# A change to a kernel

A Trainium2 kernel in raw Bass for eight cores. Each change is traced through the code before it is run; then its result is given, and at the end why.

## The inputs

From the reference program:

~~~python
D_MODEL = 1024
BATCH = 1
SEQ = 2048
DEPTH = 1
CHUNK = 64
Q_BLOCK = 128
EPS = 1e-6
FOX_HEADS = 8
FOX_HD = 64
FOX_W = FOX_HEADS * FOX_HD
MLA_HEADS = 8
MLA_NOPE = 64
MLA_ROPE = 32
MLA_V = 64
Q_LORA = 256
KV_LORA = 128
ROPE_THETA = 10000.0
MLA_W = MLA_HEADS * MLA_V
MIX_W = FOX_W + MLA_W
IN_SIZES = (FOX_W, FOX_W, FOX_W, FOX_HEADS, Q_LORA, KV_LORA, MLA_ROPE)
IN_COLS = int(sum(IN_SIZES))
IN_SPLITS = [int(s) for s in np.cumsum(IN_SIZES)[:-1]]
D_FF = 4 * D_MODEL
kernel_name = "hymba_fox_mla_sqrelu_block"
_drawn_inputs = setup_inputs
def setup_inputs(seed: int = 0) -> dict:
    key = jax.random.key(seed)
    ks = jax.random.split(key, 16)
    L = DEPTH
    def w(k, shape, fan_in):
        return jax.random.normal(k, shape, jnp.float32) * fan_in ** -0.5
    def gain(k, shape):
        return 1.0 + 0.05 * jax.random.normal(k, shape, jnp.float32)
    return {
        "x": jax.random.normal(ks[0], (BATCH, SEQ, D_MODEL), jnp.float32),
        "g_mix": gain(ks[1], (L, D_MODEL)),
        "w_in": w(ks[2], (L, D_MODEL, IN_COLS), D_MODEL),
        "b_f": 3.0 + 0.5 * jax.random.normal(ks[3], (L, FOX_HEADS), jnp.float32),
        "g_q": gain(ks[4], (L, Q_LORA)),
        "w_q_up": w(ks[5], (L, Q_LORA, MLA_HEADS * (MLA_NOPE + MLA_ROPE)), Q_LORA),
        "g_kv": gain(ks[6], (L, KV_LORA)),
        "w_kv_up": w(ks[7], (L, KV_LORA, MLA_HEADS * (MLA_NOPE + MLA_V)), KV_LORA),
        "w_o": w(ks[8], (L, MIX_W, D_MODEL), MIX_W),
        "g_mlp": gain(ks[9], (L, D_MODEL)),
        "w_ff1": w(ks[10], (L, D_MODEL, D_FF), D_MODEL),
        "w_ff2": w(ks[11], (L, D_FF, D_MODEL), D_FF),
        "g_final": gain(ks[12], (D_MODEL,)),
    }
def setup_inputs(seed=0):
    import zlib
    import numpy as np
    out = dict(_drawn_inputs(seed))
    spreads = {}
    factors = {'g_mix': 2.825, 'g_q': 8.0, 'g_kv': 8.0, 'g_mlp': 4.827}
    for name, (base, spread) in spreads.items():
        noise = np.random.default_rng([zlib.crc32(name.encode()), seed]).standard_normal(out[name].shape)
        drawn = base * np.exp(spread * noise) if base else spread * noise
        out[name] = __import__('jax').numpy.asarray(drawn.astype(out[name].dtype))
    for name, factor in factors.items():
        out[name] = (out[name] * factor).astype(out[name].dtype)
    return out
~~~

## The kernel

This version passes the check below. Parts that the changes do not touch are left out, as marked.

~~~python
from contextlib import ExitStack
from dataclasses import dataclass
from typing import Any
import numpy as np
import concourse.bass as bass
from concourse import mybir
F32 = mybir.dt.float32
F32R = mybir.dt.float32r
BF16 = mybir.dt.bfloat16
ALU = mybir.AluOpType
ACT = mybir.ActivationFunctionType
AX_X = mybir.AxisListType.X
CORES = 8
P = 128
SEQ, D_MODEL, D_FF = 2048, 1024, 4096
HEADS, HD = 8, 64
ROPE = 32
MLA_K = HD + ROPE
CHUNK = 64
# ... lines 20 to 22 left out
KC = D_MODEL // P
OWN = SEQ // CORES
BT = 256
BLOCKS = 1 + SEQ // BT
KT = SEQ // P
STEP = P // CORES
HALF = 512
# ... lines 30 to 57 left out
def cols(i, size):
    return slice(i * size, (i + 1) * size)
# ... lines 60 to 96 left out
def project(nc, ctx, block, io, keep, feat, v_dram, aug, fixed):
    sb, sem = makers(nc, ctx, "p")
    QTR = 4
# ... lines 100 to 136 left out
    gains, lat_gains = sb("gains", [P, KC]), sb("lat_gains", [P, 3])
    ones, junk = sb("ones", [P, P]), raw_rest[:, 2 * W_HEADS + 4 * BT:2 * W_HEADS + 4 * BT + P]
    ident, trig_q = keep["ident"], keep["trig_q"]
# ... lines 140 to 149 left out
    nq, ql_n = sums_home[:, 0:4, :], sb("ql_n", [P, 2, OWN])
# ... lines 151 to 172 left out
    def rope_raw(r):
        first = 4 * (r // 2) + r % 2
        return keep["q_raw"][2 * ROPE:3 * ROPE, first:first + 3:2, :]
# ... lines 176 to 182 left out
    def acts(n, c, tokens=slice(0, BT)):
        return act_hi[:, n % 2, c, tokens], act_lo[:, n % 2, c, tokens]
    def weights(c, first, width):
        return wk_hi[:, c, first:first + width], wk_lo[:, c, first:first + width]
    def v_part(n, t, c):
        return product(v_ps[t][:, :, :].rearrange("p a c -> p (a c)"), acts(n, c, cols(t, P)), wv[c], c == 0, c == KC - 1)
    def values(n, t):
        return nc.scalar.activation(v_stage[t], by_head(v_ps[t]), ACT.Identity, scale=rstd_t[:, n, t:t + 1]
# ... lines 191 to 195 left out
    def _(sp):
# ... lines 197 to 217 left out
        sp.dma_start(gains[:, :], io["gain_mix"]).then_inc(gains_landed, 16)
        consts = [(fixed, io["fixed_rows"]), (ident[:, :], io["ident"]), (trig_q[:, :], io["trig_q"]),
# ... lines 220 to 260 left out
    def _(pool):
        def add(out, a, b):
            return nc.gpsimd.tensor_tensor(out, a, b, ALU.add)
        def add_squares(n):
            first = QTR * n
            pool.wait_ge(squared, first + 2)
            if n > 0:
                pool.wait_ge(summed, first)
            add(lanes[:, :, :], square[:, 0], square[:, 1]).then_inc(summed, 1)
            for q in range(2, QTR):
                pool.wait_ge(squared, first + q + 1)
                pool.wait_ge(summed, first + q - 1)
                add(lanes[:, :, :], lanes[:, :, :], square[:, q % 2]).then_inc(summed, 1)
            pool.wait_ge(summed, first + QTR - 1)
# ... lines 275 to 289 left out
    def _(act):
# ... lines 291 to 300 left out
        def high_weight(i):
# ... lines 302 to 308 left out
            else:
                if i == 2 * KC - SHARED:
                    act.wait_ge(q_chunk_done, KC)
                nc.scalar.activation(wv[i - KC][0], w_raw[i % RAW][:, W_KEYS:W_KV], ACT.Identity,
                                     scale=gains[:, i - KC:i - KC + 1])
                dst, width = wk_hi[:, i - KC, :], W_KEYS
            c = i % KC
            nc.scalar.activation(dst, w_raw[i % RAW][:, 0:width], ACT.Identity, scale=gains[:, c:c + 1]
# ... lines 317 to 338 left out
        def gates(n):
# ... lines 340 to 344 left out
            steps = ((gate_z, gate[rows, n % 2, :], ACT.Identity, 1.0, bias[rows, :]),
# ... lines 346 to 348 left out
            for k, (dst, src, func, scale, add) in enumerate(steps):
                op = nc.scalar.activation(dst[rows, :], src, func, scale=scale, bias=add)
# ... lines 351 to 396 left out
    def _(dve):
# ... lines 398 to 406 left out
        def low_weight(i):
# ... lines 408 to 411 left out
            else:
                hi, lo, width = wk_hi[:, c, :], wk_lo[:, c, :], W_KEYS
                nc.vector.scalar_tensor_tensor(wv[c][1], w_raw[i % RAW][:, W_KEYS:W_KV], gains[:, c:c + 1],
                                               wv[c][0].bitcast(F32), ALU.mult, ALU.subtract)
            nc.vector.scalar_tensor_tensor(lo, w_raw[i % RAW][:, 0:width], gains[:, c:c + 1], hi.bitcast(F32),
# ... lines 417 to 442 left out
        def by_token(n):
            if n == 1:
                dve.wait_ge(const_landed, 16 * 7)
            for t in range(2):
                op = nc.vector.tensor_tensor_reduce(junk[:, :], rstd[:, n % 2, cols(t, P)], ident[:, :], 1.0, 0.0,
# ... lines 448 to 484 left out
        def rotate(r):
            b, odd = divmod(r, 2)
# ... lines 487 to 595 left out
    def _(pe):
        def k_part(n, m, c, shared=False):
            return product(k_ps[m // 2][:, m % 2, :], weights(c, COL_K + m * P, P), acts(n, c),
                           c == 0 and not (shared and m % 2), c == KC - 1, shared)
        def lm_part(n, i, c, shared=False):
            out = lm_ps[:, 0, :] if i == 0 else lm_ps[0:MISC, 1, :]
            w = weights(c, COL_LAT, KV_LORA) if i == 0 else weights(c, COL_MISC, MISC)
            return product(out, w, acts(n, c), c == 0 and not (shared and i), c == KC - 1, shared)
# ... lines 604 to 630 left out
        for c in range(KC):
            pe.wait_ge(w_ready, c + 1)
            pe.wait_ge(x_ready, c // XC + 1)
            for m in range(W_Q // P):
                last = product(q_ps[m // 2][:, m % 2, :], [w[c % Q_SLOTS][:, cols(m, P)] for w in wq], acts(0, c),
# ... lines 636 to 712 left out
UNIT = 4
UNITS = KT // UNIT
MAX_CHUNKS = [(1, 0, None), (1, 1, None), (1, 2, 0), (1, 3, HALF), (0, 0, 0), (0, 1, HALF)]
def fox(nc, ctx, block, io, keep, p, feat, v_dram, aug, fixed):
    sb, sem = makers(nc, ctx, "f")
    NU = HEADS * UNITS
# ... lines 719 to 737 left out
    PAIR = HALF // OWN
    def of_head(q, h):
        return q[:, h // PAIR, cols(h % PAIR, OWN)]
    def of_heads(q, first, count):
        return q[:, first // PAIR:(first + count) // PAIR, :]
# ... lines 743 to 754 left out
    mask, ident, ident_b = keep["fox_mask"], keep["ident"], keep["ident_b"]
# ... lines 756 to 773 left out
    before = [("max", 0, k) for k in range(6)] + [("row", 0, 0)]
    beside = {(h, u): [] for h in range(HEADS) for u in range(UNITS)}
    for h in range(HEADS):
        if 0 < h < HEADS - 1:
            beside[h, 0] += [("max", h + 1, k) for k in range(3, 6)]
            beside[h, 1] += [("row", h + 1, 0)]
        elif h == 0:
            beside[0, 0] += [("max", 1, k) for k in range(6)]
            beside[0, 1] += [("row", 1, 0)]
        lat_max = [("lat_max", h, k) for k in range(6)]
        if h + 1 < HEADS:
            beside[h, 1] += lat_max[:3]
            beside[h, 2] += lat_max[3:] + [("lat_turn", h, 0)]
        else:
            beside[h, 0] += lat_max[:3]
            beside[h, 1] += lat_max[3:]
            beside[h, 2] += [("lat_turn", h, 0)]
        if h + 2 < HEADS:
            beside[h, 3] += [("max", h + 2, k) for k in range(3)]
        if h == HEADS - 1:
            beside[h, 3] += [("lat_row", h // 2, 0)]
        elif h and h % 2 == 0:
            beside[h, 1] = [("lat_row", h // 2 - 1, 0)] + beside[h, 1]
    order = before + [x for part in beside.values() for x in part]
# ... lines 798 to 808 left out
    def first_col(u):
        return min(UNIT * STEP * u, OWN - NARROW)
    @block.sync
    def _(sp):
        def by_chunk(rows):
            return rows.rearrange("p (c n) -> p c n", c=CHUNKS)
        def load_keys(h):
            if h >= 2:
                sp.wait_ge(scored, UNITS * (h - 1))
# ... lines 818 to 820 left out
        def load_low_keys(h):
            if h >= 2:
                sp.wait_ge(scored, UNITS * (h - 1))
# ... lines 824 to 869 left out
        for h in range(2, HEADS):
            load_keys(h)
            load_low_keys(h)
            sp.wait_ge(weighed, UNITS * (h - 1))
# ... lines 874 to 914 left out
    def _(act):
# ... lines 916 to 919 left out
        def copy_output(h):
            act.wait_ge(weighed, UNITS * (h + 1))
# ... lines 922 to 924 left out
            nc.scalar.activation(o_raw[rows:rows + HD, h // 2, :], o_ps[0:HD, h % 2, 0:OWN], ACT.Copy)
            for k in range(HD // ONES):
                last = nc.scalar.activation(sums[rows + k * ONES:rows + (k + 1) * ONES, h // 2, :],
                                            o_ps[HD:HD + ONES, h % 2, 0:OWN], ACT.Copy)
            last.then_inc(o_read, 1)
        def exponentials(i):
            h, u = divmod(i, UNITS)
# ... lines 932 to 934 left out
            seen = slice(UNIT * STEP * u, OWN)
# ... lines 936 to 956 left out
        for b in range(2):
            act.wait_ge(p.plain_done, b + 1)
            nc.scalar.activation(p.nq[:, cols(b, 2), :], p.plain_ps[b][:, :, :], ACT.Copy, scale=MLA_K ** -0.5
                                 ).then_inc(p.plain_high, 1)
        repeat_keys(0)
        nc.scalar.activation(warm[:, :], ident[:, 0:1], ACT.Exp)
# ... lines 963 to 972 left out
        for i in range(NU):
            h, u = divmod(i, UNITS)
            if i + 2 < NU:
# ... lines 976 to 981 left out
            if u == UNITS - 1 and h + 2 < HEADS:
# ... lines 983 to 985 left out
    def _(dve):
# ... lines 987 to 991 left out
        def read(x):
# ... lines 993 to 1019 left out
            elif kind == "row":
                nc.vector.tensor_copy(of_head(qa_all, h)[ROW_M:ROW_M + 1], src[0:1, 0:OWN]).then_inc(x_read, 1)
# ... lines 1022 to 1024 left out
            else:
                part, low_half = divmod(h, 2)
# ... lines 1027 to 1042 left out
        for i in range(NU):
            for x in beside[divmod(i, UNITS)]:
                read(x)
    @block.tensor
    def _(pe):
        def score_chunk(x):
            kind, h, k = x
            i = INDEX[x]
            if i >= 2:
                pe.wait_ge(x_read, i - 1)
            if i == len(before):
                pe.wait_ge(abs_ready, 2)
            out = x_bank(i)
            if kind == "max":
                if k == 0:
                    pe.wait_ge(k_landed[h % 2], 32 * (h // 2 + 1))
                    if h < 2:
                        pe.wait_ge(one_landed[h], 16)
                    if h == 0:
                        pe.wait_ge(minus_landed, 16)
                    if h % GROUP == 0:
                        pe.wait_ge(q_high, h // GROUP + 1)
                t, c, _ = MAX_CHUNKS[k]
                last = nc.tensor.matmul(out, of_head(qa_all, h)[0:ROWS, cols(t, P)], keys_hi[h % 2][0:ROWS, c, :],
                                        start=True, stop=True)
            elif kind == "lat_max":
                t, c, _ = MAX_CHUNKS[k]
                if h % GROUP == 0 and k == 0:
                    pe.wait_ge(abs_high, h // GROUP + 1)
                    pe.wait_ge(qr_high, h // GROUP + 1)
                    pe.wait_ge(qr_ready, h // GROUP + 1)
                nc.tensor.matmul(out, qabs_hi[:, h, cols(t, P)], lat_hi[:, cols(c, HALF)], start=True, stop=False)
                last = nc.tensor.matmul(out, qr[0:3 * ROPE, h, cols(t, P)], krs[0:3 * ROPE, cols(c, HALF)],
                                        start=False, stop=True)
            elif kind == "row":
                pe.wait_ge(max_done, h + 1)
                for t in range(2):
                    last = nc.tensor.transpose(out[0:1, cols(t, P)], neg_max[:, h % 2, t:t + 1], ident[:, :])
            elif kind == "lat_row":
                pe.wait_ge(x_read, INDEX["lat_max", 2 * h + 1, 5] + 2)
                for k in range(4):
                    last = nc.tensor.transpose(out[0:1, cols(k, P)], neg_lat[:, 2 * h + k // 2, k % 2:k % 2 + 1], ident[:, :])
            else:
                part, low_half = divmod(h, 2)
                for t in range(4):
                    src = (lat_hi, lat_lo)[low_half][:, cols(4 * part + t, P)].bitcast(F32)
                    last = nc.tensor.transpose(out[:, cols(t, P)], src, ident[:, :])
            last.then_inc(x_scored, 1)
        def tile_of(i, b):
            return s_bank(i)[:, b // 2, cols(b % 2, OWN)]
        def scores(i):
            h, u = divmod(i, UNITS)
# ... lines 1095 to 1120 left out
            last.then_inc(scored, 1)
        def weigh(i, b):
            h, u = divmod(i, UNITS)
            s, j = h % 2, UNIT * u + b
            lo = min(STEP * j, OWN - FEWEST)
            if b == 0:
                if u == 0:
                    if h == 0:
                        pe.wait_ge(v_front_landed, 32)
                    elif h % 2:
                        pe.wait_ge(v_landed[1], 16 * (h // 2 + 1))
                    else:
                        pe.wait_ge(v_landed[0], 16 + 32 * (h // 2))
                    if h < 2:
                        pe.wait_ge(ones_set, h + 1)
                    if h == 1:
                        pe.wait_ge(p.rope_in, 4)
                    if h >= 2:
                        pe.wait_ge(o_read, h - 1)
                if i == UNITS - 1:
                    pe.wait_ge(v_landed[0], 16)
                pe.wait_ge(exped, i + 1)
            last = nc.tensor.matmul(o_ps[0:HD + ONES, s, lo:OWN], value_tile(s, j), e_full[i % E_SLOTS][:, b, lo:],
                                    start=j == 0, stop=j == KT - 1)
            if b == UNIT - 1:
                last.then_inc(weighed, 1)
        def absorb_heads(heads):
            for h in heads:
                g, k = divmod(h, GROUP)
                rows, out = cols(h % 2, HD), absorbed(g)[:, h % 2, k // 2, :]
                last = nc.tensor.matmul(out, keep["absorb_raw"][rows, h // 2, :], p.nq[rows, h // 2, :], start=True, stop=True)
                if k == GROUP - 1:
                    last.then_inc(abs_done, 1)
        maxima, row = before[:-1], before[-1]
        pe.wait_ge(p.v_read, 2 * (LAST - 1))
        for c in range(KC):
            last = p.value_part(LAST, 1, c)
            if c == KC - 1:
                last.then_inc(p.v_done, 1)
            k = c - (KC - len(maxima))
            if k == 0:
                pe.wait_ge(p.lm_read, LAST)
                pe.wait_ge(p.var_done, p.lat_summed)
            if k >= 0:
                score_chunk(maxima[k])
        pe.wait_ge(p.plain_high, 2)
        pe.wait_ge(p.absorb_landed, 16)
        absorb_heads(range(GROUP))
        score_chunk(row)
        pe.wait_ge(p.v_read, 2 * LAST)
        pe.wait_ge(p.rope_in, 2)
        absorb_heads(range(GROUP, HEADS))
# ... lines 1173 to 1181 stand in the diff
                weigh(i, b)
def latent(nc, io, keep, o_hi, o_lo):
    with ExitStack() as ctx:
        sb, sem = makers(nc, ctx, "m")
        GROUP = 4
        GROUPS = HEADS // GROUP
        NU = GROUPS * KT
        SLOTS = 4
        PER = KT // 2
        lats, turned = (keep["lat_hi"], keep["lat_lo"]), keep["latt"]
        krs, qabs, qr = keep["krs"], (keep["qabs_hi"], keep["qabs_lo"]), keep["qr"]
        MIN_COLS = NARROW // GROUP
        SUM_LAG = 1
        SPLIT_AT = range(KT - 2 * W_SPLIT, KT)
        w_hi, w_lo = keep["w_first_hi"], keep["w_first_lo"]
        FOX_AT = 8
        e_full = sb("e_full", [P, SLOTS, 2, HALF])
        o_sb, inv = sb("o", [P, 2, HALF]), sb("inv", [P, HALF])
        added_up = sb("added_up", [P, GROUPS, 2, HALF])
        ol = keep["ol"]
        wv_raw = sb("wv_raw", [P, HEADS, P])
        wv = [keep["wv_hi"], keep["wv_lo"]]
        mask, ident_b = keep["lat_mask"], keep["ident_b"]
        ones = keep["ones"]
        s_ps = keep["psum"][:, 0:4, :].rearrange("p (a b) c -> p a b c", a=2)
        o_ps, m_ps = keep["psum"][:, 4:6, :], keep["psum"][:, 6:8, :]
        wv_landed, ones_set = sem("wv_landed"), sem("ones_set")
        scored, exped, weighed = sem("scored"), sem("exped"), sem("weighed")
        cleared, added, summed = sem("cleared"), sem("added"), sem("summed")
        copied, normed, dve_step = sem("copied"), sem("normed"), sem("dve_step")
        weights_landed, w_high = sem("weights_landed"), sem("w_high")
        wv_high, wv_ready, fox_normed, fox_high, fox_ready = (sem("wv_high"), sem("wv_ready"), sem("fox_normed"),
                                                               sem("fox_high"), sem("fox_ready"))
        def pieces(j):
            own = j % PER * STEP
            lo = min(own, P - MIN_COLS)
            diagonal = (0, j // PER, lo, own + CHUNK // CORES - lo)
            return [diagonal, (1, 1, 0, 0)] if j < PER else [diagonal]
        with nc.Block() as block:
            @block.sync
            def _(sp):
                sp.dma_start(wv_raw[:, :, :], io["w_v_up"]).then_inc(wv_landed, 16)
                for t in range(W_RAW):
                    sp.dma_start(keep["w_raw"][:, t, :], io["w_o"][t]).then_inc(weights_landed, 16)
                sp.wait_ge(weights_landed, 16 * W_RAW)
            @block.gpsimd
            def _(pool):
                pool.wait_ge(wv_high, 1)
                nc.gpsimd.tensor_tensor(wv[1][:, :, :], wv_raw[:, :, :], wv[0][:, :, :].bitcast(F32), ALU.subtract
                                        ).then_inc(wv_ready, 1)
                pool.wait_ge(fox_high, 1)
                nc.gpsimd.tensor_tensor(o_lo[:, 0:4, :], keep["q_raw"][:, 0:4, :], o_hi[:, 0:4, :].bitcast(F32),
                                        ALU.subtract).then_inc(fox_ready, 1)
            @block.scalar
            def _(act):
# ... lines 1237 to 1254 left out
                for i in range(NU):
                    g, j = divmod(i, KT)
                    if i + 2 < NU:
# ... lines 1258 to 1266 left out
                    if j % PER == PER - 1 and i + 1 < NU:
                        copy_output(g, j // PER)
            @block.vector
            def _(dve):
# ... lines 1271 to 1274 left out
                def add_up(i):
                    g, j = divmod(i, KT)
# ... lines 1277 to 1303 left out
                beside = {1 + k: (norm_fox, (k,)) for k in range(5)}
                for n in range(2 * GROUPS - 1):
                    beside.update({(n + 1) * PER + SUM_LAG + 1 + k: (norm, (*divmod(n, 2), k)) for k in range(GROUP + 3)})
                add_up(0)
                for i in range(NU + SUM_LAG):
                    if i + 1 < NU:
                        add_up(i + 1)
                    if i in beside:
                        step, which = beside.pop(i)
# ... lines 1313 to 1319 left out
                assert not beside
            @block.tensor
            def _(pe):
                def heads(ap, lo=0):
                    return ap.rearrange("p (h c) -> p h c", h=GROUP)[:, :, lo:]
                def scores(i):
                    g, j = divmod(i, KT)
# ... lines 1327 to 1340 left out
                def weigh(i):
                    g, j = divmod(i, KT)
# ... lines 1343 to 1350 left out
                def sum_up(n):
                    g, t = divmod(n, 2)
                    pe.wait_ge(added, (n + 1) * PER)
                    if g > 0:
                        pe.wait_ge(normed, n - 1)
                    nc.tensor.matmul(m_ps[:, t, :], ones[:, :], added_up[:, g, t, :], start=True, stop=True).then_inc(summed, 1)
                for i in range(2):
                    scores(i)
                pe.wait_ge(ones_set, 1)
                for i in range(NU):
                    if i + 2 < NU:
                        scores(i + 2)
                    weigh(i)
                    if i % PER == SUM_LAG and i > PER:
                        sum_up(i // PER - 1)
                sum_up(2 * GROUPS - 1)
def finish(nc, io, keep, o_hi, o_lo, out):
    with ExitStack() as ctx:
        sb, sem = makers(nc, ctx, "c")
        RAW, RING = W_RAW, 6
        TT = OWN // P
        FT = D_FF // P
        LEAD = 2
        HIDDEN = 3
        FOX = KC // 2
        GROUP = 4
        stream = [("o", t) for t in range(KC)] + [("in", f) for f in range(LEAD)]
        for f in range(FT):
            stream += [("in", f + LEAD)] * (f + LEAD < FT) + [("out", f)]
        TILE = {x: i for i, x in enumerate(stream)}
        raw = keep["w_raw"]
        OWN_SLOTS = RING - W_SPLIT
        ring = []
        for part in ("hi", "lo"):
            first, own = keep[f"w_first_{part}"], sb(f"w_{part}", [P, OWN_SLOTS, D_MODEL], F32R)
            ring.append([first[:, i, :] for i in range(W_SPLIT)] + [own[:, i, :] for i in range(OWN_SLOTS)])
        w_hi, w_lo = ring
        wv, ol = [keep["wv_hi"], keep["wv_lo"]], keep["ol"]
        o_last, inv = sb("o_last", [P, HALF]), sb("inv", [P, HALF])
        x_own = keep["q_raw"][:, :, :].rearrange("p a b -> p (a b)").rearrange("p (t d) -> p t d", t=TT)
        x2 = keep["work_raw"][:, :].rearrange("p (t d) -> p t d", t=TT)
        works = [keep["work_hi"], keep["work_lo"]]
        acts = [t[:, 0:KC * OWN].rearrange("p (c n) -> p c n", c=KC) for t in works]
        h_hi, h_lo = (t[:, KC * OWN:(KC + HIDDEN) * OWN].rearrange("p (c n) -> p c n", c=HIDDEN) for t in works)
        relu = sb("relu", [P, 2, OWN])
        hidden = keep["absorb_raw"][:, :, :].rearrange("p a b -> p (a b)").rearrange("p (b n) -> p b n", b=2)
        junk = keep["lat_hi"][:, 0:D_MODEL]
        gains, last_gain = sb("gains", [P, KC]), keep["latt"][:, 0:KC, :].rearrange("p t c -> p (t c)")
        small = sb("small", [P, 8, TT])
        half_sums = sb("half_sums", [P, TT, 2])
        ident = keep["ident"]
        y_ps = keep["psum"][:, 0:4, :].rearrange("p (t b) c -> p t b c", t=TT)
        t_ps, u_ps = keep["psum"][:, 4:6, :], keep["psum"][:, 6:8, :]
        o_ps, m_ps = t_ps[:, 1, :], u_ps[:, 1, :]
# ... lines 1405 to 1410 stand in the diff
        half_done = sem("half_done")
        normed, up_done, up_high, up_ready = sem("normed"), sem("up_done"), sem("up_high"), sem("up_ready")
        x2_done, turned, act_high, act_ready = sem("x2_done"), sem("turned"), sem("act_high"), sem("act_ready")
        u_read, h_squared, h_high, h_ready = (sem("u_read"), sem("h_squared"), sem("h_high"),
                                                     sem("h_ready"))
        summed, factor_done, y_done, final_in, dev_in, dev_done = (
            sem("summed"), sem("factor_done"), sem("y_done"), sem("final_in"), sem("dev_in"), sem("dev_done"))
        scaled, dve_step, stored = sem("scaled"), sem("dve_step"), sem("stored")
        gained, root_done, act_scaled = sem("gained"), sem("root_done"), sem("act_scaled")
        SUM, MEAN, FACTOR, REST2, VAR2, DEV2, ROOT2, ROUGH2 = range(8)
        A, B, C = range(FT - 3, FT)
        LAST_PARTS = [(A, 0, 0), (A, 0, 1), (B, 0, 0), (B, 0, 1), (A, 1, 0), (B, 1, 0),
                      (C, 0, 0), (C, 0, 1), (C, 1, 0), (A, 1, 1), (B, 1, 1), (C, 1, 1)]
        with nc.Block() as block:
            @block.sync
            def _(sp):
                source = {"o": io["w_o"], "in": io["w_ff1"], "out": io["w_ff2"]}
                for i, (kind, t) in enumerate(stream):
                    if i < RAW:
                        continue
                    if i == RAW:
                        sp.dma_start(x_own[:, :, :], io["x_own"].rearrange("(t p) d -> p t d", p=P)).then_inc(x_landed, 16)
                        for dst, src in ((gains[:, :], io["gain_mlp"]),
                                         (last_gain[:, :], io["gain_final"].to_broadcast([P, D_MODEL]))):
                            sp.dma_start(dst, src).then_inc(const_landed, 16)
                    if i >= RAW + W_SPLIT:
                        sp.wait_ge(w_ready, i - RAW + 1 - W_SPLIT)
                    sp.dma_start(raw[:, i % RAW, :], source[kind][t]).then_inc(w_landed[i % RAW], 16)
                for t in range(TT):
                    for half, done in ((0, scaled), (1, act_scaled)):
                        sp.wait_ge(done, t + 1)
                        sp.dma_start(out[cols(t, P), cols(half, HALF)], x2[:, t, cols(half, HALF)]).then_inc(stored, 16)
                sp.wait_ge(stored, 16 * TT * 2)
            @block.scalar
            def _(act):
                def high_weight(i):
                    if i >= RAW:
                        act.wait_ge(w_landed[i % RAW], 16 * (i // RAW))
                    if i >= RING:
                        act.wait_ge(w_used, i - RING + 1)
# ... lines 1451 to 1457 stand in the diff
                    if f >= 2:
                        act.wait_ge(h_squared, f - 1)
                    nc.scalar.activation(relu[:, f % 2, :], h_ps[:, f % 2, 0:OWN], ACT.Relu).then_inc(u_read, 1)
                    act.wait_ge(h_squared, f + 1)
                    if f >= HIDDEN:
                        act.wait_ge(w_used, TILE["out", f - HIDDEN] + 1)
                    nc.scalar.activation(h_hi[:, f % HIDDEN, :], hidden[:, f % 2, :], ACT.Copy).then_inc(h_high, 1)
                def high_output(p):
                    act.wait_ge(up_done, p + 1)
                    nc.scalar.activation(o_hi[:, FOX + p, :], up_ps[p], ACT.Copy).then_inc(up_high, 1)
                for i in range(W_SPLIT, FOX):
                    high_weight(i)
                for p in range(2):
                    high_output(p)
                for i in range(FOX, RING):
                    high_weight(i)
                for p in range(2, HEADS // 2):
                    high_output(p)
                for i in range(RING, KC + LEAD):
                    high_weight(i)
                act.wait_ge(const_landed, 16 * 2)
                for c in range(KC):
                    high_act(c)
                high_weight(KC + LEAD)
                for t in range(TT):
                    act.wait_ge(x2_done, 2 * TT)
                    if t:
                        act.wait_ge(summed, t)
                    nc.scalar.activation(junk[:, :], x2[:, t, :], ACT.Square, accum_out=small[:, SUM, t:t + 1]
                                         ).then_inc(summed, 1)
                done = KC + LEAD + 1
                for f in range(FT):
                    relus(f)
                    for i in range(done, min(done + 2, len(stream))):
                        high_weight(i)
                    done = min(done + 2, len(stream))
                assert done == len(stream)
                for t in range(TT):
                    for half in range(2):
                        act.wait_ge(final_in, 2 * t + half + 1)
                        if t or half:
                            act.wait_ge(summed, TT + 2 * t + half)
                        nc.scalar.activation(junk[:, cols(half, HALF)], x2[:, t, cols(half, HALF)], ACT.Square,
                                             accum_out=half_sums[:, t, half:half + 1]).then_inc(summed, 1)
                    act.wait_ge(dev_in, t + 1)
                    nc.scalar.activation(small[:, DEV2, t:t + 1], small[:, VAR2, t:t + 1], ACT.Sqrt).then_inc(dev_done, 1)
                for t in range(TT):
                    act.wait_ge(gained, t + 1)
                    act.wait_ge(root_done, t + 1)
                    nc.scalar.activation(x2[:, t, cols(1, HALF)], x_own[:, t, cols(1, HALF)], ACT.Copy,
                                         scale=small[:, ROOT2, t:t + 1]).then_inc(act_scaled, 1)
            @block.gpsimd
            def _(pool):
                for t in range(TT):
                    pool.wait_ge(final_in, 2 * t + 2)
                    nc.gpsimd.tensor_tensor(x_own[:, t, cols(1, HALF)], x2[:, t, cols(1, HALF)], last_gain[:, cols(1, HALF)],
                                            ALU.mult).then_inc(gained, 1)
            @block.vector
            def _(dve):
                link = Chain(dve, dve_step)
                def low_weight(i):
                    dve.wait_ge(w_high, i + 1 - W_SPLIT)
                    nc.vector.tensor_tensor(w_lo[i % RING], raw[:, i % RAW, :], w_hi[i % RING].bitcast(F32),
# ... lines 1521 to 1527 stand in the diff
                    if f >= 2:
                        dve.wait_ge(h_ready, f - 1)
                    r = relu[:, f % 2, :]
                    nc.vector.tensor_tensor(hidden[:, f % 2, :], r, r, ALU.mult).then_inc(h_squared, 1)
                def low_hidden(f):
                    dve.wait_ge(h_high, f + 1)
                    nc.vector.tensor_tensor(h_lo[:, f % HIDDEN, :], hidden[:, f % 2, :], h_hi[:, f % HIDDEN, :].bitcast(F32),
                                            ALU.subtract).then_inc(h_ready, 1)
                def low_output(p):
                    dve.wait_ge(up_high, p + 1)
                    nc.vector.tensor_tensor(o_lo[:, FOX + p, :], up_ps[p], o_hi[:, FOX + p, :].bitcast(F32), ALU.subtract
                                            ).then_inc(up_ready, 1)
                for i in range(FOX):
                    if i >= W_SPLIT:
                        low_weight(i)
                    link(nc.vector.reciprocal(inv[:, cols(i, P)], m_ps[:, cols(i, P)]))
                hi, lo = (w[:, 1].rearrange("p h c -> p (h c)") for w in ol[1])
                link(nc.vector.tensor_tensor(o_last[:, :], o_ps, inv[:, :], ALU.mult))
                link(nc.vector.tensor_copy(hi, o_last[:, :]))
                nc.vector.tensor_tensor(lo, o_last[:, :], hi.bitcast(F32), ALU.subtract).then_inc(normed, 1)
                for p in range(2):
                    low_output(p)
                for i in range(FOX, RING):
                    low_weight(i)
                for p in range(2, HEADS // 2):
                    low_output(p)
                for i in range(RING, KC + LEAD):
                    low_weight(i)
                dve.wait_ge(x_landed, 16)
                for half in range(2):
                    if half == 0:
                        dve.wait_ge(half_done, 1)
                    else:
                        dve.wait_ge(const_landed, 16 * 2)
                        for c in range(4):
                            low_act(c)
                        dve.wait_ge(w_used, KC)
                    for t in range(TT):
                        nc.vector.tensor_tensor(x2[:, t, cols(half, HALF)], y_ps[:, t, half, :], x_own[:, t, cols(half, HALF)],
                                                ALU.add).then_inc(x2_done, 1)
                for c in range(4, KC):
                    low_act(c)
                low_weight(KC + LEAD)
                dve.wait_ge(summed, TT)
                link(nc.vector.tensor_scalar(small[:, MEAN, :], small[:, SUM, :], 1.0 / D_MODEL, EPS, ALU.mult, ALU.add))
                nc.vector.reciprocal(small[:, FACTOR, :], small[:, MEAN, :]).then_inc(factor_done, 1)
                done = KC + LEAD + 1
                for f in range(FT):
                    squares(f)
                    for i in range(done, min(done + 1, len(stream))):
                        low_weight(i)
# ... lines 1579 to 1582 left out
                def add_last(t):
                    for half in range(2):
                        dve.wait_ge(y_done, 2 * t + half + 1)
                        part = x2[:, t, cols(half, HALF)]
                        nc.vector.scalar_tensor_tensor(part, y_ps[:, t, half, :], small[:, FACTOR, t:t + 1], part, ALU.mult,
                                                       ALU.add).then_inc(final_in, 1)
                def last_variance(t):
                    dve.wait_ge(summed, TT + 2 * t + 1)
                    link(nc.vector.tensor_scalar(small[:, REST2, t:t + 1], half_sums[:, t, 0:1], 1.0 / D_MODEL, EPS,
                                                 ALU.mult, ALU.add))
                    dve.wait_ge(summed, TT + 2 * t + 2)
                    nc.vector.scalar_tensor_tensor(small[:, VAR2, t:t + 1], half_sums[:, t, 1:2], 1.0 / D_MODEL,
                                                   small[:, REST2, t:t + 1], ALU.mult, ALU.add).then_inc(dev_in, 1)
                def last_inverse(t):
                    var, dev, r, a = (small[:, k, t:t + 1] for k in (VAR2, DEV2, ROOT2, ROUGH2))
                    dve.wait_ge(dev_done, t + 1)
                    link(nc.vector.reciprocal(r, dev))
                    link(nc.vector.tensor_tensor(a, r, r, ALU.mult))
                    link(nc.vector.tensor_tensor(a, a, var, ALU.mult))
                    link(nc.vector.tensor_scalar(a, a, -0.5, 1.5, ALU.mult, ALU.add))
                    nc.vector.tensor_tensor(r, r, a, ALU.mult).then_inc(root_done, 1)
                def scale_last(t):
                    dve.wait_ge(root_done, t + 1)
                    first = x2[:, t, cols(0, HALF)]
                    nc.vector.scalar_tensor_tensor(first, first, small[:, ROOT2, t:t + 1], last_gain[:, cols(0, HALF)],
                                                   ALU.mult, ALU.mult).then_inc(scaled, 1)
                dve.wait_ge(factor_done, 1)
                add_last(0)
                last_variance(0)
                add_last(1)
                last_inverse(0)
                last_variance(1)
                scale_last(0)
                last_inverse(1)
                scale_last(1)
            @block.tensor
            def _(pe):
                def product(out, w, a, start, stop):
                    for k, (i, j) in enumerate(((0, 0), (0, 1), (1, 0))):
                        op = nc.tensor.matmul(out, w[i], a[j], start=start and k == 0, stop=stop and k == 2)
                    return op
                def split(i):
                    if i >= W_SPLIT:
                        pe.wait_ge(w_ready, i + 1 - W_SPLIT)
                def part_out(x, left, t, half, first, final):
                    i = TILE[x]
                    return product(y_ps[:, t, half, :], [a[:, cols(t, P)] for a in left],
                                   [w[i % RING][:, cols(half, HALF)] for w in ring], first, final)
                def rows_out(x, left, first, final):
                    split(TILE[x])
                    for t in range(TT):
                        for half in range(2):
                            last = part_out(x, left, t, half, first, final)
                    last.then_inc(w_used, 1)
                def heads_out(t):
                    return ("o", t), (o_hi[:, t, :], o_lo[:, t, :])
# ... lines 1639 to 1657 stand in the diff
                        for n, (a, b) in enumerate(((0, 0), (0, 1), (1, 0))):
                            last = nc.tensor.matmul(up_ps[p], wv[a][:, h, :], ol[g][b][:, :, k, :],
                                                    start=h % 2 == 0 and n == 0, stop=h % 2 == 1 and n == 2)
                    last.then_inc(up_done, 1)
                for t in range(FOX - 1):
                    rows_out(*heads_out(t), t == 0, False)
                for p in range(2):
                    values_up(p)
                rows_out(*heads_out(FOX - 1), False, False)
                pe.wait_ge(normed, 1)
                for p in range(2, HEADS // 2):
                    values_up(p)
                for half in range(2):
                    for k in range(FOX, KC):
                        if half == 0:
                            pe.wait_ge(up_ready, k - FOX + 1)
                            split(TILE["o", k])
                        for t in range(TT):
                            last = part_out(*heads_out(k), t, half, False, k == KC - 1)
                        if half == 1:
                            last.then_inc(w_used, 1)
                            if k == KC - 3:
                                for c in range(4):
# ... lines 1681 to 1691 stand in the diff
                    rows_out(("out", f), (h_hi[:, f % HIDDEN, :], h_lo[:, f % HIDDEN, :]), f == 0, False)
                hidden_in(FT - 1)
                for f, t, half in LAST_PARTS:
                    pe.wait_ge(h_ready, f + 1)
                    split(TILE["out", f])
                    last = part_out(("out", f), (h_hi[:, f % HIDDEN, :], h_lo[:, f % HIDDEN, :]), t, half, False, f == C)
                    if f == C:
                        last.then_inc(y_done, 1)
def program(nc, io, out):
    feat = nc.dram_tensor("feat", [2, W_HEADS, SEQ], F32).ap()
    v_dram = nc.dram_tensor("v_dram", [HEADS, P, KT, HD], F32).ap()
    fixed = nc.dram_tensor("fixed", [4, SEQ], F32).ap()
    aug = nc.dram_tensor("aug", [HEADS, 2, SEQ], F32).ap()
    with ExitStack() as kept:
        keep = {"psum": kept.enter_context(nc.psum_tensor("psum", [P, 8, HALF], F32))}
        def hold(name, shape, dt):
            keep[name] = kept.enter_context(nc.sbuf_tensor(f"k_{name}", shape, dt))
        hold("lat_hi", [P, SEQ], F32R)
        hold("lat_lo", [P, SEQ], F32R)
        hold("krs", [P, SEQ], F32R)
        hold("q_raw", [P, HEADS, OWN], F32)
        hold("work_hi", [P, 2 * KC * BT], F32R)
        hold("work_lo", [P, 2 * KC * BT], F32R)
        hold("work_raw", [P, KC * BT], F32)
        hold("absorb_raw", [P, HEADS // 2, P], F32)
        hold("ident", [P, P], F32)
        hold("ident_b", [P, P], BF16)
        hold("fox_mask", [P, 4 * STEP], BF16)
        hold("lat_mask", [P, 5 * (CHUNK // CORES)], BF16)
        hold("trig_q", [2 * ROPE, OWN], F32)
        hold("value_hi", [P, KC * W_HEADS], F32R)
        hold("qr", [P, HEADS, OWN], F32R)
        hold("latt", [P, KT, P], F32)
        for i, name in enumerate(("qabs_hi", "qabs_lo")):
            keep[name] = keep["value_hi"][:, cols(i, HEADS * OWN)].rearrange("p (h n) -> p h n", h=HEADS)
        with ExitStack() as ctx, nc.Block() as block:
            projected = project(nc, ctx, block, io, keep, feat, v_dram, aug, fixed)
            fox(nc, ctx, block, io, keep, projected, feat, v_dram, aug, fixed)
        hold("o_hi", [P, KC, OWN], F32R)
        hold("o_lo", [P, KC, OWN], F32R)
        hold("w_raw", [P, W_RAW, D_MODEL], F32)
        hold("w_first_hi", [P, W_SPLIT, D_MODEL], F32R)
        hold("w_first_lo", [P, W_SPLIT, D_MODEL], F32R)
        hold("wv_hi", [P, HEADS, P], F32R)
        hold("wv_lo", [P, HEADS, P], F32R)
        hold("ones", [P, P], F32)
        places = [[keep[k][:, KC // 2:, :] for k in ("o_hi", "o_lo")], [keep[k][:, 0:4, :] for k in ("qabs_hi", "qabs_lo")]]
        keep["ol"] = [[ap.rearrange("p a b -> p (a b)").rearrange("p (t h c) -> p t h c", t=2, h=4) for ap in pair]
                      for pair in places]
        latent(nc, io, keep, keep["o_hi"], keep["o_lo"])
        finish(nc, io, keep, keep["o_hi"], keep["o_lo"], out)
def swapped(first):
    part = first + np.arange(ROPE)
    return np.concatenate([part, np.roll(part, ROPE // 2)])
def angles():
    half = ROPE // 2
# ... lines 1748 to 1751 left out
def shape_constants(core):
# ... lines 1753 to 1759 left out
    first = CHUNK // CORES
    lat_mask = np.concatenate([np.full((P, 4 * first), MASKED), np.tile(np.where(p < CHUNK, 0.0, MASKED), (1, first))], axis=1)
    return {
        "trig_k": trig,
        "trig_q": trig[:, core::CORES],
        "ident": np.eye(P, dtype=np.float32),
# ... lines 1766 to 1771 left out
def kernel(**inputs):
# ... lines 1773 to 1809 left out
    for core in range(CORES):
# ... lines 1811 to 1814 left out
    out_own = nc.dram_tensor("out", [OWN, D_MODEL], F32, kind="ExternalOutput").ap()
# ... lines 1816 to 1818 left out
    for core in range(CORES):
        out[core::CORES] = results[core]["out"]
    return out[None]
~~~

## The check

Each version is built for the chip and then run in the instruction-level simulator with its race detector on. The run must end, and the outputs must be finite and agree with the reference within bounds. A version can fail by a data race, a semaphore race, a deadlock, NaN or inf, wrong values, a read of memory that it has not written, or a refusal by the build. The simulator fills memory that was never written with NaN and refuses most reads of bytes that still belong to an earlier tile.

## Change 1, to the kernel above

~~~diff
--- before.py
+++ after.py
@@ -1173,9 +1173,13 @@
         for i in range(2):
             scores(i)
         for i in range(NU):
+            extra = beside[divmod(i, UNITS)]
+            if i % UNITS == UNITS - 1 and i + 2 < NU:
+                for x in extra[:1]:
+                    score_chunk(x)
+                extra = extra[1:]
             if i + 2 < NU:
                 scores(i + 2)
-            extra = beside[divmod(i, UNITS)]
             for b in range(UNIT):
                 for x in extra[len(extra) * b // UNIT:len(extra) * (b + 1) // UNIT]:
                     score_chunk(x)
@@ -1405,6 +1409,7 @@
         up_ps = [bank[:, i, 0:OWN] for i in range(2) for bank in (t_ps, u_ps)]
         h_ps = t_ps
         turn_ps = [bank[:, i, 0:OWN] for bank in (t_ps, u_ps) for i in range(2)]
+        turn_ps += [u_ps[:, i, 0:OWN] for i in range(2)] + [y_ps[:, t, 0, 0:OWN] for t in range(2)]
         const_landed, x_landed = sem("const_landed"), sem("x_landed")
         w_landed = [sem(f"w_landed{i}") for i in range(RAW)]
         w_high, w_ready, w_used = sem("w_high"), sem("w_ready"), sem("w_used")
@@ -1451,7 +1456,7 @@
                     nc.scalar.activation(w_hi[i % RING], raw[:, i % RAW, :], ACT.Copy).then_inc(w_high, 1)
                 def high_act(c):
                     act.wait_ge(turned, c + 1)
-                    nc.scalar.activation(acts[0][:, c, :], turn_ps[c % 4], ACT.Identity, scale=gains[:, c:c + 1]
+                    nc.scalar.activation(acts[0][:, c, :], turn_ps[c], ACT.Identity, scale=gains[:, c:c + 1]
                                          ).then_inc(act_high, 1)
                 def relus(f):
                     act.wait_ge(w_used, TILE["in", f] + 1)
@@ -1521,7 +1526,7 @@
                                             ALU.subtract).then_inc(w_ready, 1)
                 def low_act(c):
                     dve.wait_ge(act_high, c + 1)
-                    nc.vector.scalar_tensor_tensor(acts[1][:, c, :], turn_ps[c % 4], gains[:, c:c + 1],
+                    nc.vector.scalar_tensor_tensor(acts[1][:, c, :], turn_ps[c], gains[:, c:c + 1],
                                                    acts[0][:, c, :].bitcast(F32), ALU.mult, ALU.subtract).then_inc(act_ready, 1)
                 def squares(f):
                     dve.wait_ge(u_read, f + 1)
@@ -1639,19 +1644,20 @@
                 def turn(c):
                     for t in range(TT):
                         pe.wait_ge(x2_done, TT * (c // 4) + t + 1)
-                        last = nc.tensor.transpose(turn_ps[c % 4][:, cols(t, P)], x2[:, t, cols(c, P)], ident[:, :])
+                        last = nc.tensor.transpose(turn_ps[c][:, cols(t, P)], x2[:, t, cols(c, P)], ident[:, :])
                     last.then_inc(turned, 1)
-                def hidden_in(f):
+                def hidden_in(f, first=0, count=KC):
                     i = TILE["in", f]
                     split(i)
                     if f >= 2:
                         pe.wait_ge(u_read, f - 1)
-                    for c in range(KC):
-                        if f == 0:
-                            pe.wait_ge(act_ready, max(c + 1, 5))
+                    for c in range(first, first + count):
+                        if f < LEAD:
+                            pe.wait_ge(act_ready, c + 1)
                         last = product(h_ps[:, f % 2, 0:OWN], [w[i % RING][:, cols(c, P)] for w in ring],
                                        [a[:, c, :] for a in acts], c == 0, c == KC - 1)
-                    last.then_inc(w_used, 1)
+                    if c == KC - 1:
+                        last.then_inc(w_used, 1)
                 def values_up(p):
                     for h in (2 * p, 2 * p + 1):
                         g, k = divmod(h, GROUP)
@@ -1681,11 +1687,14 @@
                                     turn(c)
                     if half == 0:
                         last.then_inc(half_done, 1)
+                pe.wait_ge(act_ready, 2)
+                for f in range(LEAD):
+                    hidden_in(f, 0, KC // 2)
+                pe.wait_ge(act_ready, 4)
                 for c in range(4, KC):
-                    pe.wait_ge(act_ready, c - 3)
                     turn(c)
                 for f in range(LEAD):
-                    hidden_in(f)
+                    hidden_in(f, KC // 2, KC // 2)
                 for f in range(A):
                     hidden_in(f + LEAD)
                     pe.wait_ge(h_ready, f + 1)
~~~

### Trace

1. The diff, in order.
   - Fox PE loop: on the last unit of a head, the first entry of `beside` is scored before `scores(i + 2)`. This touches `x_bank`, `x_read`, `k_landed`, `scored`.
   - `turn_ps` grows from 4 to 8 entries.
   - `high_act` and `low_act` read `turn_ps[c]` instead of `turn_ps[c % 4]`.
   - `turn` writes `turn_ps[c]`.
   - `hidden_in` gets `first`, `count`, a per-chunk `act_ready` wait for f < LEAD, and `w_used` only at c == 7.
   - PE tail: first halves of hidden 0 and 1, a wait for `act_ready` 4, turns 4 to 7, then second halves. The wait `act_ready >= c - 3` before each turn goes.

2. Fox trips. NU is 32.
   - i=3: `beside[0,3]` is max(2,0), (2,1), (2,2). The first is scored early and two remain. The slices `2*b//4` give 0,0,1,1,2, so they go at b=1 and b=3.
   - i=15: h=3, the same with head 5.
   - i=27: h=6, h+2=8, so the list is empty and `extra[:1]` is harmless.
   - i=31: i+2<32 is false, so the old path runs.
   - The relative order of chunks is unchanged, so `INDEX`, the bank alternation and the `x_read >= i - 1` arithmetic still match the order in which DVE reads.

3. Can the early chunk deadlock? Max(h+2,0) waits for `k_landed[h % 2]` at the next multiple of 32. `load_keys(h+2)` waits for `scored >= UNITS * (h + 1)` = 4h+4. At i=4h+3, units 0 to 4h+4 have been scored, so the count reaches 4h+5. For i=3 that is 5 against 4. The preceding SP iteration waits for `weighed >= 4h`, and weigh 4h+2 has been issued, giving 4h+3. Neither needs `scores(i + 2)`. The `x_read` wait names a chunk two places back, already issued on PE, whose read on DVE comes in list order. Part of the SP code and the body of `read` are left out; the printed waits show no cycle.

4. Does the early chunk lose an ordering that `scores(i + 2)` gave? That call is unit 1 of head h+1. The chunk carries its own waits: `x_read`, `k_landed`, and for head 4 `q_high`. DVE writes `ROW_M` of head h+2 only for its row chunk, after its maxima. The load into slot h%2 was released only after head h's units had finished, and the Trainium skill's TensorE page has matmuls complete in program order. This suspicion closes on the chunk's own waits; the bodies of `scores` and `x_bank` are left out.

5. Banks in finish. `y_ps[:, t, half]` is bank 2t+half; `t_ps` is 4, 5; `u_ps` is 6, 7. The old list gives banks 4, 5, 6, 7. The added entries are `u_ps[:, 0]`, `u_ps[:, 1]`, `y_ps[:, 0, 0]`, `y_ps[:, 1, 0]`: banks 6, 7, 0, 2. Each slice is [128, 256] fp32, 1 KiB, within a bank. `h_ps` is banks 4, 5. PSUM is legal for PE writes and for ACT and DVE reads, and each DVE op still has a single PSUM tensor input.

6. Do the first halves overwrite turns 0 or 1? Hidden 0 starts bank 4 and hidden 1 starts bank 5. `pe.wait_ge(act_ready, 2)` comes first. `low_act(1)` waits for `act_high >= 2`, so both engines' reads of banks 4 and 5 are complete. Chunks 0 to 3 then wait for `act_ready` 1 to 4, so `acts` is complete in both parts for each. Concurrent reads of turns 2 and 3 are in banks 6 and 7. Closed.

7. Turns 4 and 5 write banks 6 and 7, last read for turns 2 and 3. `pe.wait_ge(act_ready, 4)` covers both engines. The removed wait per turn protected turns 4 to 7 against chunks 0 to 3 respectively; this single 4 covers all of them.

8. Turns 6 and 7 write banks 0 and 2. Are these still being read into x2? For c >= 4, `x2_done` reaches 2+t+1 = 3, then 4. The adds run half 0 for both t (counts 1, 2), then half 1 (3, 4). Count 4 was awaited by turn 4 at t=1, so all four y banks have been read. They may then be overwritten: `rows_out(("out", 0), ..., f == 0, False)` starts every y bank afresh. Are turns 6 and 7 read before that? The second half of `hidden_in` waits for `act_ready` up to 8 first. Ordered.

9. Open groups. Banks 4 and 5 hold partial sums across turns 4 to 7. The Trainium skill's PSUM page says `first_mm` clears only the bank its output is in; the transposes go to 6, 7, 0, 2. The second halves have start = (c == 0) False, so they accumulate, and c == 7 carries stop. Interleaving hidden 0 and hidden 1 is harmless too, since they have separate banks.

10. Does ACT collide with DVE in one bank? `high_act(4)` reads bank 6 after `turned >= 5`, and turn 4 follows `act_ready` 4, after `low_act(2)` has finished with bank 6. `high_act(6)` reads bank 0 after the x2 adds. For the same c, the low read waits for the high one. No overlap.

11. Waiting cycle? DVE does `low_act(0)` to `(3)`, then waits for `w_used >= 8`. PE gives 8 at the end of the half-1 loop, before its new `act_ready` waits. The first halves need only `act_ready` 4, available before x2 half 1. Turns 4 to 7 need `x2_done` 4, which DVE supplies after `w_used` 8. ACT runs `high_act` 0 to 7 without a wait on PE beyond `turned`; DVE follows with `low_act` 4 to 7. No circle.

12. Weights. in0 is tile 8, slot 2; in1 is tile 9, slot 3. Both are split in the `range(RING, KC + LEAD)` loops, before the acts; tile 9 needs `w_used >= 4`, reached by rows_out of o0 to o3. First halves do not increment. Second halves raise `w_used` to 9, then 10, matching `relus` with `TILE["in", f] + 1`. Tile 10 goes to slot 4 and needs only 5; tile 14, which returns to slot 2, needs 9. Slots 2 and 3 survive both halves. Later calls use defaults, so c ends at 7 and the increment fires: tile 10 gives 11. Hidden 2 reuses bank 4 after `u_read >= 1`.

13. No race, cycle, stale sum or illegal operand appears. The riskiest new access is the writing of turns 6 and 7 into banks 0 and 2; `x2_done` at 4 closes its front and `act_ready` up to 8 closes its back. The remaining uncertainty lies in the unprinted fox lines around the early max chunk. The forecast is a pass.

Verdict before the run: it passes the check (chance of passing: 89 in 100).

### Result

The version passed the check. It also gave the right result on a Trainium2 chip.

## Why change 1 passed

A near version failed with a data race:

~~~text
PsumBankConflict: PSUM bank conflict (core 0): Activation READ(psum) and the earlier PE WRITE(psum) both use PSUM bank 6, partitions 0-31, and nothing orders them: the earlier instruction is PE instruction #2875 and engine Activation is only synchronized with PE instructions through #2873.
Prior Instruction I-7053 :  PE Matmult wait:S[c_x2_done]>=4 out=[dt.float32@psum_set+3456:[[4096, 128], [1, 128]]] in=[dt.float32@k_ident_set:[[128, 128], [1, 128]], dt.float32@k_work_raw_set+1664:[[2048, 128], [1, 128]]] start_tensor_calc=True stop_tensor_calc=True is_transpose=True tile_size=(128, 128) tile_position=(0, 0)  update:S[c_turned]++1
[cut]
~~~

From that version to this one:

~~~diff
--- before.py
+++ after.py
@@ -1410,5 +1410,5 @@
         h_ps = t_ps
         turn_ps = [bank[:, i, 0:OWN] for bank in (t_ps, u_ps) for i in range(2)]
-        turn_ps += [u_ps[:, i, cols(half, OWN)] for i in range(2) for half in range(2)]
+        turn_ps += [u_ps[:, i, 0:OWN] for i in range(2)] + [y_ps[:, t, 0, 0:OWN] for t in range(2)]
         const_landed, x_landed = sem("const_landed"), sem("x_landed")
         w_landed = [sem(f"w_landed{i}") for i in range(RAW)]
~~~

The tightest place is the run of turns 4 to 7: between one turn and the next PE waits only for `x2_done`, which turn 4 has already seen at 4, and never for a reader of the turn before, while Activation already reads the earlier ones. The line that keeps this right is `turn_ps += [u_ps[:, i, 0:OWN] for i in range(2)] + [y_ps[:, t, 0, 0:OWN] for t in range(2)]`, which puts them in banks 6, 7, 0 and 2, one bank each. `pe.wait_ge(act_ready, 4)` clears the old readers of 6 and 7, and `x2_done` at 4 clears those of 0 and 2.

The near version took both halves of each `u_ps` bank, so turns 4 and 5 shared bank 6, and 6 and 7 shared bank 7. The message's write starts at element 3456 = 6 * 512 + 384 and reads `k_work_raw_set+1664` = 1024 + 5 * 128: turn 5, t = 1. The Activation read is likely `high_act(4)`. Its `turned >= 5` orders PE only through #2873, likely turn 4's last transpose, and #2875 comes later. The columns are disjoint, yet the bank is the same.

The deciding rule is in the message and in the Trainium skill's PSUM page: two engines must be ordered per bank and quadrant, whatever the addresses. The page counts such a collision as a real hardware error. The near version on a chip: not run.

The trace in hindsight. The forecast was right. Steps 5 and 9 decided it by listing banks 6, 7, 0 and 2 for turns 4 to 7; steps 7 and 8 cleared the earlier readers of those banks. Step 10 tested Activation against DVE, but the trace never put the question that the near version fails: PE writing turn c + 1 while Activation reads turn c. Its bank list answers that question without saying so.

Steps 3 and 4 rested partly on the left-out fox code, including `scores`, `x_bank` and `read`. The simulator pass settles that doubt for the checker, and the correct chip result shows no harm in the run made there.

To carry over. When waits between successive PSUM writes are removed and the destinations are spread out instead, work out the bank of every destination: two disjoint column ranges of one bank still conflict when one engine writes and another reads unordered.
